# A change to a kernel

A Trainium2 kernel in Tile. Each change is traced through the code before it is run; then its result is given, and at the end why.

## The inputs

From the reference program:

~~~python
D_MODEL = 1024
BATCH = 1
SEQ = 1024
DEPTH = 1
SSM_WIDTH = D_MODEL // 4
SSM_GROUP = 16
SSM_GROUPS = SSM_WIDTH // SSM_GROUP
SSM_STATE = 64
RET_HEAD_DIM = 64
RET_WIDTH = D_MODEL // 4
RET_HEADS = RET_WIDTH // RET_HEAD_DIM
RET_CHUNK = 128
ATT_HEAD_DIM = 64
ATT_WIDTH = D_MODEL // 2
ATT_HEADS = ATT_WIDTH // ATT_HEAD_DIM
DILATED_BRANCHES = ((128, 1), (512, 4), (2048, 16))
ATT_BLOCK = 128
MIX_WIDTH = SSM_WIDTH + RET_WIDTH + ATT_WIDTH
IN_WIDTH = SSM_WIDTH + 4 * RET_WIDTH + 3 * ATT_WIDTH
D_FF = 4 * D_MODEL
DEEPNORM_ALPHA = (2 * DEPTH) ** 0.25
DEEPNORM_BETA = (8 * DEPTH) ** -0.25
LN_EPS = 1e-5
DT_MIN = 1e-3
DT_MAX = 1e-1
kernel_name = "hymba_s5_retnet_longnet_deepnorm"
_first_inputs = setup_inputs
_narrow_inputs = setup_inputs
~~~

The reference program's inputs, by name, type and shape:

~~~text
x: float32 [1, 1024, 1024]
w_in: float32 [1, 1024, 2816]
ssm_lambda_re: float32 [1, 16, 64]
ssm_lambda_im: float32 [1, 16, 64]
ssm_b_re: float32 [1, 16, 64, 16]
ssm_b_im: float32 [1, 16, 64, 16]
ssm_c_re: float32 [1, 16, 16, 64]
ssm_c_im: float32 [1, 16, 16, 64]
ssm_d: float32 [1, 256]
ssm_log_dt: float32 [1, 16]
ssm_w_glu: float32 [1, 256, 256]
ssm_b_glu: float32 [1, 256]
ssm_out_norm: float32 [1, 256]
ret_out_norm: float32 [1, 256]
attn_out_norm: float32 [1, 512]
w_out: float32 [1, 1024, 1024]
ln1_w: float32 [1, 1024]
ln1_b: float32 [1, 1024]
mlp_w1: float32 [1, 1024, 4096]
mlp_w2: float32 [1, 4096, 1024]
ln2_w: float32 [1, 1024]
ln2_b: float32 [1, 1024]
~~~

## The kernel

This version passes the check below. Parts that the changes do not touch are left out, as marked.

~~~python
import math
from contextlib import ExitStack
import numpy as np
import concourse.bass as bass
import concourse.tile as tile
from concourse import mybir
from concourse._compat import with_exitstack
from concourse.masks import make_identity
F32 = mybir.dt.float32
F32R = mybir.dt.float32r
I32 = mybir.dt.int32
AF = mybir.ActivationFunctionType
ALU = mybir.AluOpType
PSUM = bass.MemoryType.PSUM
S = 1024
D = 1024
FF = 4096
NKT = D // 128
EPS = 1e-5
ALPHA = 2.0 ** 0.25
NH = 8
NU = 32
LAG = 2
AHEAD = 2
LN2_HI = 0.693359375
LN2_LO = math.log(2.0) - LN2_HI
LOG2E = 1.0 / math.log(2.0)
MAGIC = 12582912.0
TWO_PI = 2.0 * math.pi
PI_A = 6.28125
PI_B = float(np.float32(0.0019340515136718750))
PI_C = TWO_PI - PI_A - PI_B
GELU_C = math.sqrt(2.0 / math.pi)
RET_LG = [math.log(1.0 - 2.0 ** (-5.0 - h)) for h in range(4)]
def shape_tables():
    qi = np.arange(128)[:, None]
    x = np.arange(S)[None, :]
    d = 896 + qi - x
    mult = ((d <= 128).astype(np.float64) + ((d % 4 == 0) & (d <= 512)) + (d % 16 == 0))
    ok = (d >= 0) & (mult > 0)
    lnc = np.log(np.where(ok, mult, 1.0))
    bias = np.stack([np.where(ok, 2.0 ** -(h + 1.0) * d - lnc, 1e30) for h in range(NH)])
    i = np.arange(128)
    df = i[None, :] - i[:, None]
    dm = np.stack([np.where(df >= 0, np.exp(np.maximum(df, 0) * lg), 0.0) for lg in RET_LG])
    dmat = dm.reshape(2, 2, 128, 128).transpose(2, 1, 0, 3)
    zeta = np.concatenate([np.repeat(np.exp((127.0 - i) * lg)[:, None], 64, 1) for lg in RET_LG], 1)
# ... lines 48 to 52 left out
class Clock:
    def __init__(self):
        self.t = {}
        self.done = {}
        self.psum = {}
        self.wait = {}
        self.dma = 0.0
    @staticmethod
    def span(ap):
        pitch = max(1, ap.ap[0][0])
        lo = ap.offset % pitch if ap.space != bass.MemoryType.DRAM else 0
        hi = lo + sum((n - 1) * abs(st) for st, n in list(ap.ap)[1:]) + 1
        return (ap.tensor.name, lo, hi) if ap.space != bass.MemoryType.DRAM else (ap.tensor.name, 0, 1 << 40)
    def ready(self, aps):
        r = 0.0
        for ap in aps:
            n, lo, hi = self.span(ap)
            for a, b, t in self.done.get(n, ()):
                if a < hi and b > lo:
                    r = max(r, t)
        return r
    def op(self, eng, cost, ins, out, lat=0.12):
        start = max(self.t.get(eng, 0.0), self.ready(ins))
        names = [ap.tensor.name for ap in list(ins) + list(out)]
        for n in names:
            if n in self.wait:
                start = max(start, self.wait.pop(n))
        end = start + cost
        self.t[eng] = end
        self.note(out, end + lat)
        for n in names:
            if n in self.psum:
                self.psum[n][0] = max(self.psum[n][0], end)
        return end
    def note(self, out, end):
        for ap in out:
            n, lo, hi = self.span(ap)
            keep = [d for d in self.done.get(n, ()) if not (lo <= d[0] and d[1] <= hi)]
            self.done[n] = keep + [(lo, hi, end)]
    def bank(self, ap, tag, bufs):
        q = self.psum.setdefault("#" + tag, [])
        cell = [0.0]
        q.append(cell)
        self.psum[ap.tensor.name] = cell
        if len(q) > bufs:
            self.wait[ap.tensor.name] = q.pop(0)[0] + 0.1
class Engine:
    def __init__(self, eng, name, clock):
        self.eng, self.name, self.clock = eng, name, clock
    def cost(self, m, out, ins, kw):
        n = int(np.prod(out.shape[1:]))
        if self.name == "act":
            return 0.2 + 0.00083 * n + (0.28 if kw.get("accum_out") is not None else 0.0)
        if self.name == "pool":
            if kw.get("op") == ALU.pow:
                return 0.13 + 0.15 * n
            return 0.13 + 0.0021 * n
        if m == "reciprocal":
            return 0.1 + 0.0063 * n
        fast = m in ("tensor_copy", "tensor_scalar", "tensor_scalar_mul", "tensor_scalar_add") and ins[0].space != PSUM
        return 0.1 + (0.00052 if fast else 0.00104) * n
    def __getattr__(self, m):
        fn = getattr(self.eng, m)
        def call(*a, **kw):
            r = fn(*a, **kw)
            is_ap = lambda v: hasattr(v, "tensor") and hasattr(v, "offset")
            out = [v for k, v in kw.items() if k in ("out", "accum_out") and is_ap(v)]
            ins = [v for k, v in kw.items() if k not in ("out", "accum_out") and is_ap(v)]
            pos = [v for v in a if is_ap(v)]
            if "out" not in kw:
                out.insert(0, pos.pop(0))
            ins = pos + ins
            c = self.clock
            if m == "dma_start":
                q = c.op(self.name, 0.06 if self.name == "sp" else 1.0, [], [])
                c.dma = max(c.dma, q, c.ready(ins)) + int(np.prod(out[0].shape)) * 4 / 330e3
                c.note(out, c.dma + 2.0)
            else:
                c.op(self.name, self.cost(m, out[0], ins or out, kw), ins, out)
            return r
        return call
class Stream:
    def __init__(self, clock):
        self.clock = clock
        self.flags = set()
        self.parts = []
    def add(self, gen, first=False):
        self.parts.insert(0 if first else len(self.parts), [gen, None])
    def when(self, part):
        w = part[1]
        if isinstance(w, str):
            return 0.0 if w in self.flags else None
        return self.clock.ready(w) if w else 0.0
    def advance(self):
        now = self.clock.t.get("pe", 0.0) + 0.05
        best = None
        for part in self.parts:
            r = self.when(part)
            if r is None:
                continue
            r = max(r, now)
            if best is None or r < best[0] - 1e-9:
                best = (r, part)
        if best is None:
            raise RuntimeError("waiting for %s" % [q[1] for q in self.parts])
        part = best[1]
        try:
            part[1] = next(part[0])
        except StopIteration:
            self.parts.remove(part)
    def until(self, *flags):
        while not all(n in self.flags for n in flags):
            self.advance()
@with_exitstack
def trunk_kernel(ctx: ExitStack, tc: tile.TileContext, t_in, out):
    nc = tc.nc
    clock = Clock()
    pe, act, dve, pool, sp = (Engine(e, n, clock) for e, n in (
        (nc.tensor, "pe"), (nc.scalar, "act"), (nc.vector, "dve"), (nc.gpsimd, "pool"), (nc.sync, "sp")))
    G = lambda n: t_in[n]
    x_d = G("x")[0]
    w_in = G("w_in")[0]
    w_out = G("w_out")[0]
    w1_d = G("mlp_w1")[0]
    w2_d = G("mlp_w2")[0]
    out_d = out[0]
    ctx.enter_context(tc.manual_schedule())
    cst = ctx.enter_context(tc.tile_pool(name="cst", bufs=1))
    bigp = ctx.enter_context(tc.tile_pool(name="bigp", bufs=1))
    up = ctx.enter_context(tc.tile_pool(name="up", bufs=NU))
    hp = ctx.enter_context(tc.tile_pool(name="hp", bufs=4))
    sm = ctx.enter_context(tc.tile_pool(name="sm", bufs=2))
    pp = ctx.enter_context(tc.tile_pool(name="pp", bufs=8, space=PSUM))
    dram = ctx.enter_context(tc.tile_pool(name="dram", bufs=1, space=bass.MemoryType.DRAM))
    mix_d = dram.tile([8, 128, S], F32, name="mix_d")
    st_ = Stream(clock)
    flag = st_.flags.add
    def U(shape, dt=F32, name="u"):
        return up.tile(shape, dt, tag="u", name=name)
    def H(shape, dt=F32, name="h"):
        return hp.tile(shape, dt, tag="h", name=name)
    def PM(shape=(128, 512)):
        t = pp.tile(list(shape), F32, tag="main", bufs=3, name="pm")
        clock.bank(t, "main", 3)
        return t
    def PS(shape=(128, 512), name="ps"):
        t = pp.tile(list(shape), F32, tag="side", bufs=5, name=name)
        clock.bank(t, "side", 5)
        return t
    def f(ap):
        return ap.bitcast(F32)
    def tt(eng, o, a, b, op):
        eng.tensor_tensor(out=o, in0=a, in1=b, op=op)
    def stt(o, a, s, b, op0, op1):
        dve.scalar_tensor_tensor(out=o, in0=a, scalar=s, in1=b, op0=op0, op1=op1)
    def tsc(o, a, s1, s2, op0, op1):
        dve.tensor_scalar(out=o, in0=a, scalar1=s1, scalar2=s2, op0=op0, op1=op1)
    M, A_, SUB = ALU.mult, ALU.add, ALU.subtract
    def mm(ps, a, b, start, stop):
        n = int(np.prod(b.shape[1:]))
        nc.tensor.matmul(ps, a, b, start=start, stop=stop)
        clock.op("pe", max(0.112, n * 0.000415) if a.dtype == F32R else max(0.21, n * 0.00166), [a, b], [ps])
    def tr(ps, a, idn):
        nc.tensor.transpose(ps, a, idn)
        clock.op("pe", 0.108, [a], [ps])
    def mm3(ps, ah, al, bh, bl, first, last):
        mm(ps, ah, bh, first, False)
        mm(ps, ah, bl, False, False)
        mm(ps, al, bh, False, last)
    ident = cst.tile([128, 128], F32, name="ident")
    make_identity(nc, ident)
    ones = cst.tile([128, 128], F32, name="ones")
    pool.memset(ones, 1.0)
    nhalf = cst.tile([128, 1], F32, name="nhalf")
    pool.memset(nhalf, -0.5)
    cols = cst.tile([128, 24], F32, name="cols")
    rss = cols[:, 16:24]
    retw, ssmw, bglu, attw = cols[:, 0:2], cols[:, 2:4], cols[:, 4:6], cols[:, 8:12]
    def w_dma(src, shape):
        raw = U(shape, name="wraw")
        sp.dma_start(out=raw, in_=src)
        return raw
    def w_split(raw, shape, hi=None, lo=None, eng=None, scale=None):
        hi = U(shape, F32R, "whi") if hi is None else hi
        lo = U(shape, F32R, "wlo") if lo is None else lo
        if scale is not None:
            act.activation(hi, raw, AF.Copy, scale=scale)
            stt(lo, raw, scale, f(hi), M, SUB)
        else:
            act.copy(hi, raw)
            tt(eng or pool, lo, raw, f(hi), SUB)
        return hi, lo
    def kp_view(src):
        return src.rearrange("(k p) c -> p k c", p=128)
    def units_chunk(c0):
        return [(kp_view(w_in[a * 512:(a + 1) * 512, c0:c0 + 256]), [128, 4, 256]) for a in range(2)]
    def units_tile(src, c0):
        return [(kp_view(src[:, c0:c0 + 128]), [128, NKT, 128])]
    XA = bigp.tile([128, NKT, S], F32R, tag="A", name="XA")
    XB = bigp.tile([128, NKT, S], F32R, tag="B", name="XB")
    def split_tokens(src, hi, lo):
        for a in range(2):
            ps = PS((128, 4, 128), "ps_x")
            for i in range(4):
                k = 4 * a + i
                tr(ps[:, i], src[:, k * 128:(k + 1) * 128], ident)
            h = hi(a)
            act.copy(h, ps)
            tt(dve, lo(a), ps, f(h), SUB)
    def split_x(t):
        split_tokens(xts[t], lambda a: XA[:, 4 * a:4 * a + 4, t * 128:(t + 1) * 128],
                     lambda a: XB[:, 4 * a:4 * a + 4, t * 128:(t + 1) * 128])
    def tm_groups(hl, evac, pre=None):
        for tp in range(4):
            ps = PM((128, 2, 256))
            for i in range(2):
                t = 2 * tp + i
                tok = slice(t * 128, (t + 1) * 128)
                if pre:
                    yield from pre(t)
                for k in range(NKT):
                    wh, wl = hl[k // 4]
                    yield [XB[:, k, tok], wl]
                    mm3(ps[:, i], XA[:, k, tok], XB[:, k, tok], wh[:, k % 4], wl[:, k % 4], k == 0, k == NKT - 1)
            evac(tp, ps)
    def fm_groups(hl, evac):
        wh, wl = hl[0]
        for th in range(2):
            ps = PM()
            tok = slice(th * 512, (th + 1) * 512)
            for k in range(NKT):
                yield [wl]
                mm3(ps, wh[:, k], wl[:, k], XA[:, k, tok], XB[:, k, tok], k == 0, k == NKT - 1)
            evac(th, ps)
    def u_groups(hl, evac):
        for jp in range(4):
            ps = PM((128, 2, 256))
            for i in range(2):
                j = 2 * jp + i
                for k in range(NKT):
                    wh, wl = hl[k // 4]
                    yield [wl]
                    mm3(ps[:, i], XA[:, k, j::8], XB[:, k, j::8], wh[:, k % 4], wl[:, k % 4], k == 0, k == NKT - 1)
            evac(jp, ps)
    def dense(jobs):
        raws, hls = {}, {}
        def dma(j):
            if j < len(jobs):
                raws[j] = [w_dma(*u) for u in jobs[j][0]]
        def split(j):
            if j < len(jobs):
                hls[j] = [w_split(r, u[1]) for r, u in zip(raws.pop(j), jobs[j][0])]
# ... lines 305 to 318 left out
    T = {}
    def ev_rv(tp, ps):
        if tp == 0:
            T["rv"] = [U([128, 4, 256], name=f"rv{a}") for a in range(2)]
        act.copy(T["rv"][tp // 2][:, 2 * (tp % 2):2 * (tp % 2) + 2], ps)
    def ev_rg(tp, ps):
        if tp == 0:
            T["sg"] = [U([128, 4, 256], name=f"sg{a}") for a in range(2)]
        th = H([128, 2, 256], name="rgth")
        act.activation(th, ps, AF.Tanh, scale=0.5)
        stt(T["sg"][tp // 2][:, 2 * (tp % 2):2 * (tp % 2) + 2], th, 1.0, ps, A_, M)
    def ev_rq(p):
        def g(th, ps):
            if th == 0:
                T["rq", p] = U([128, S], name=f"rq{p}")
                T["rqx", p] = U([128, S], name=f"rqx{p}")
            act.copy(T["rq", p][:, th * 512:(th + 1) * 512], ps)
            tt(dve, T["rqx", p][:, th * 512:(th + 1) * 512].rearrange("p (n q) -> p n q", q=128),
               ps.rearrange("p (n q) -> p n q", q=128),
               xiT[:, p:p + 1, :].to_broadcast([128, 4, 128]), M)
        return g
    def ev_rk(p):
        def g(th, ps):
            if th == 0:
                T["rk", p] = U([128, S], name=f"rk{p}")
            act.mul(T["rk", p][:, th * 512:(th + 1) * 512], ps, 0.125)
        return g
    def ev_u(jp, ps):
        if jp == 0:
            T["u2"] = [U([128, 8, 128], name=f"u2{a}") for a in range(2)]
        for a in range(2):
            act.copy(T["u2"][a].rearrange("p g (j h) -> p j g h", j=8)[:, 2 * jp:2 * jp + 2],
                     ps.rearrange("p j (g h) -> p j g h", g=16)[:, :, 8 * a:8 * a + 8])
    def ev_av(c):
        def g(tp, ps):
            if c == 0:
                if tp == 0:
                    T["V", 0] = [U([128, 2, 4, 2, 64], F32R, "v") for _ in range(4)]
                hi, lo = (T["V", 0][tp][:, :, :, s] for s in range(2))
                pv = ps.rearrange("p t (h d) -> p t h d", h=4)
                act.copy(hi, pv)
                tt(dve, lo, pv, f(hi), SUB)
            else:
                if tp == 0:
                    T["V1"] = [U([128, 4, 256], name="v1") for _ in range(2)]
                act.copy(T["V1"][tp // 2][:, 2 * (tp % 2):2 * (tp % 2) + 2], ps)
        return g
    def ev_qk(p, kind, scale):
        def g(th, ps):
            if th == 0:
                T[kind, p] = U([128, S], name=kind)
            act.mul(T[kind, p][:, th * 512:(th + 1) * 512], ps, scale)
        return g
    xts = []
    def load_x(t):
        xt = U([128, D], name="xt")
        for a in range(2):
            sp.dma_start(out=xt[:, a * 512:(a + 1) * 512], in_=x_d[t * 128:(t + 1) * 128, a * 512:(a + 1) * 512])
        xts.append(xt)
    load_x(0)
    def rv_groups(hl):
        def pre(t):
            for u in ((0, 1) if t == 0 else (t + 1,) if t < 7 else ()):
                yield [xts[u]]
                split_x(u)
                if u + 4 < 8:
                    load_x(u + 4)
        return tm_groups(hl, ev_rv, pre)
# ... lines 387 to 393 left out
    def qk_jobs(p):
        return [(units_tile(w_in, 1280 + 128 * p), lambda hl: fm_groups(hl, ev_qk(p, "aq", -0.125)), None),
                (units_tile(w_in, 1792 + 128 * p), lambda hl: fm_groups(hl, ev_qk(p, "ak", 1.0)), f"qk{p}")]
# ... lines 397 to 407 left out
    sp.dma_start(out=tabs, in_=G("c_tabs"))
    def small_loads():
        dq = pool
        dq.dma_start(out=retw, in_=G("ret_out_norm")[0].rearrange("(k p) -> p k", p=128))
        dq.dma_start(out=ssmw, in_=G("ssm_out_norm")[0].rearrange("(k p) -> p k", p=128))
        dq.dma_start(out=bglu, in_=G("ssm_b_glu")[0].rearrange("(k p) -> p k", p=128))
        dq.dma_start(out=attw, in_=G("attn_out_norm")[0].rearrange("(k p) -> p k", p=128))
    cut = [U([128, S], name="par"), 0]
    def carve(*shape, rows=128):
        n = int(np.prod(shape))
        if cut[1] + n > S:
            cut[:] = [U([128, S], name="par"), 0]
        v = cut[0][:rows, cut[1]:cut[1] + n]
        cut[1] += n
        names = "abcd"[:len(shape)]
        if len(shape) > 1:
            v = v.rearrange(f"p ({' '.join(names)}) -> p {' '.join(names)}", **dict(zip(names, shape)))
        return v
    def ssm_params():
# ... lines 427 to 433 left out
        for dst, src in ((bre, "ssm_b_re"), (bim, "ssm_b_im")):
# ... lines 435 to 437 left out
        for ri, src in enumerate(("ssm_c_re", "ssm_c_im")):
# ... lines 439 to 448 left out
        ps = PS((128, 3, 8), "ps_prm")
# ... lines 450 to 457 left out
        def dexp(o, x):
            tsc(w_r, x, -87.0, 88.0, ALU.max, ALU.min)
            tsc(w_n, w_r, LOG2E, MAGIC, M, A_)
            dve.tensor_scalar_add(w_n, w_n, -MAGIC)
            stt(w_r, w_n, -LN2_HI, w_r, M, A_)
            stt(w_r, w_n, -LN2_LO, w_r, M, A_)
            dve.tensor_scalar_mul(w_q, w_r, 1.0 / 40320)
            for k in (5040.0, 720.0, 120.0, 24.0, 6.0, 2.0, 1.0):
                stt(w_q, w_q, 1.0 / k, w_r, A_, M)
            tsc(w_e, w_n, 127.0, float(1 << 23), A_, M)
            dve.tensor_copy(w_i, w_e)
            stt(o, w_q, 1.0, w_i.bitcast(F32), A_, M)
# ... lines 470 to 493 left out
        for _ in range(2):
# ... lines 495 to 497 left out
        PR, PI = carve(9, 8), carve(9, 8)
# ... lines 499 to 503 left out
        def cpow(orr, oi, ar, ai, br, bi, n):
            a_r, a_i = (v.unsqueeze(1).to_broadcast([128, n, 8]) for v in (ar, ai))
            tt(dve, wp1[:, :n], br, a_r, M)
            tt(dve, wp2[:, :n], bi, a_i, M)
            tt(dve, orr, wp1[:, :n], wp2[:, :n], SUB)
            tt(dve, wp1[:, :n], br, a_i, M)
            tt(dve, wp2[:, :n], bi, a_r, M)
            tt(dve, oi, wp1[:, :n], wp2[:, :n], A_)
# ... lines 512 to 539 left out
        QR, QI = carve(12, 8), carve(12, 8)
# ... lines 541 to 551 left out
        V = [U([128, 8, 8, 16], name=f"V{i}") for i in range(2)]
        vw = U([128, 8, 8, 16], name="vw")
        def cmul(o_r, o_i, pr, pi, br, bi, w, op_r, op_i):
            tt(dve, o_r, pr, br, M)
            tt(dve, w, pi, bi, M)
            tt(dve, o_r, o_r, w, op_r)
            tt(dve, o_i, pr, bi, M)
            tt(dve, w, pi, br, M)
            tt(dve, o_i, o_i, w, op_i)
        def pw(k):
            return (v[:, k].unsqueeze(2).to_broadcast([128, 8, 16]) for v in (PR, PI))
# ... lines 563 to 573 left out
        C = carve(2, 8, 16)
        ps = PS((128, 2, 128), "ps_c")
# ... lines 576 to 587 left out
        for ri, src in enumerate((bbr, bbi)):
# ... lines 589 to 619 left out
    def ssm():
# ... lines 621 to 623 left out
        QR, QI = T.pop("Q")
        UT = [U([128, 8, 128], name=f"UT{a}") for a in range(2)]
# ... lines 626 to 632 left out
        X = [U([128, 8, 16, 8], name=f"X{ri}") for ri in range(2)]
# ... lines 634 to 645 left out
        def cstep(dr, di, sr, si, qr, qi, n):
            q_r, q_i = (v.unsqueeze(2).to_broadcast([128, 8, n]) for v in (qr, qi))
            a, b, c, d = (w[:, :, :n] for w in w4)
            tt(dve, a, sr, q_r, M)
            tt(dve, b, si, q_i, M)
            tt(dve, c, sr, q_i, M)
            tt(dve, d, si, q_r, M)
            tt(dve, a, a, b, SUB)
            tt(dve, c, c, d, A_)
            tt(dve, dr, dr, a, A_)
            tt(dve, di, di, c, A_)
# ... lines 657 to 660 left out
        CR = [carve(8, 16) for ri in range(2)]
# ... lines 662 to 712 left out
        sp.dma_start(out=wg, in_=kp_view(G("ssm_w_glu")[0]))
# ... lines 714 to 742 left out
        ps = PS((128, 8, 64), "ps_rs")
# ... lines 744 to 749 left out
    def retention():
# ... lines 751 to 754 left out
        R = [U([128, 4, 2, 128], name=f"R{a}") for a in range(2)]
# ... lines 756 to 758 left out
        for np_ in range(4):
# ... lines 760 to 809 left out
            mv = sm.tile([128, 2, 4, 2], F32, name="mv")
            for i in range(2):
                for h in range(4):
                    st = sm.tile([128, 6], F32, bufs=4, name="st")
                    dve.bn_stats(st, po[:, i, h * 64:(h + 1) * 64])
                    dve.bn_aggr(mv[:, i, h], st)
            rst = sm.tile([128, 2, 4], F32, name="rst")
# ... lines 817 to 837 left out
        for n in ("rv", "sg", ("rq", 0), ("rq", 1), ("rqx", 0), ("rqx", 1), ("rk", 0), ("rk", 1)):
            T.pop(n)
        flag("ret")
    SQ = cst.tile([128, S], F32, name="SQ")
    def attention():
        stk = {}
        def stack(h):
            p, e = h // 2, h % 2
            b, ob = slice(64 * e, 64 * e + 64), slice(64 - 64 * e, 128 - 64 * e)
            aq, ak = T["aq", p], T["ak", p]
            Qs, KH = U([128, S], F32R, "Qs"), U([128, S], F32R, "KH")
            if e == 0:
                T["KL", p] = U([128, S], F32R, "KL")
            KL = T["KL", p] if e == 0 else T.pop(("KL", p))
            act.copy(Qs[b], aq[b])
            tt(pool, Qs[ob], aq[b], f(Qs[b]), SUB)
            act.copy(KH[b], ak[b])
            dve.tensor_copy(KH[ob], f(KH[b]))
            tt(pool, KL[b], ak[b], f(KH[b]), SUB)
            bias = U([128, S], name="abias")
            sp.dma_start(out=bias, in_=G("c_bias")[h])
            stk[h] = (Qs, KH, KL, bias)
        def scores():
            i_ = 0
            for h in range(NH):
                if h == 0:
                    yield "qk0"
                    stack(0)
                Qs, KH, KL, bias = stk.pop(h)
                b = slice(64 * (h % 2), 64 * (h % 2) + 64)
                for m in range(4):
                    if i_ >= 2:
                        yield f"val{i_ - 2}"
                    Pn = []
                    for i in range(2):
                        qb = 2 * m + i
                        n = (qb + 1) * 128
                        q = slice(qb * 128, (qb + 1) * 128)
                        s = U([128, S], name="s")
                        mn = sm.tile([128, 2], F32, bufs=6, name="mn")
                        for c0 in range(0, n, 512):
                            c1 = min(n, c0 + 512)
                            yield [Qs, KL, KH, bias]
                            ps = PS(name="ps_s")
                            mm(ps[:, :c1 - c0], Qs[:, q], KH[:, c0:c1], True, False)
                            mm(ps[:, :c1 - c0], Qs[b, q], KL[b, c0:c1], False, True)
                            off = (7 - qb) * 128
                            dve.tensor_tensor_reduce(
                                out=s[:, c0:c1], in0=ps[:, :c1 - c0], in1=bias[:, off + c0:off + c1], scale=1.0,
                                scalar=3e38 if c0 == 0 else mn[:, 0:1], op0=ALU.add, op1=ALU.min,
                                accum_out=mn[:, c0 // 512:c0 // 512 + 1])
                        Pn.append((s, mn, n))
                    for s, mn, n in Pn:
                        c = (n - 1) // 512
                        yield [mn]
                        l = sm.tile([128, 2], F32, bufs=6, name="l")
                        act.activation(s[:, :n], s[:, :n], AF.Exp, scale=-1.0, bias=mn[:, c:c + 1], accum_out=l[:, 0:1])
                        yield [l]
                        dve.reciprocal(l[:, 1:2], l[:, 0:1])
                        dve.tensor_scalar_mul(s[:, :n], s[:, :n], l[:, 1:2])
                    T["P", i_] = [v[0] for v in Pn]
                    flag(f"P{i_}")
                    i_ += 1
                    if m == AHEAD and h + 1 < NH:
                        if h % 2:
                            yield f"qk{h // 2 + 1}"
                        stack(h + 1)
        def values():
            pend = []
            def pv():
                pt, po, i_, h, m, kp = pend.pop(0)
                p, e = h // 2, h % 2
                V = T["V", h // 4]
                yield [pt]
                for kb in range(2):
                    q0 = 128 * kb if kp == m else 0
                    v = V[kp][:, kb, h % 4].rearrange("p s d -> p (s d)")
                    mm(po[:, q0:256], v, pt[:, 0, kb, q0:], kp == 0 and kb == 0, False)
                    mm(po[:, q0:256], v, pt[:, 1, kb, q0:], False, kp == m and kb == 1)
                if kp < m:
                    return
                b = slice(64 * e, 64 * e + 64)
                c = slice(m * 256, (m + 1) * 256)
                if m == 0 and e == 0:
                    T["mix"] = U([128, S], name="mixp")
                vl = H([64, 256], name="vl")
                act.copy(vl, po[64:128, :256])
                tt(dve, T["mix"][b, c], po[:64, :256], vl, A_)
                yield [T["mix"][:, c]]
                if h < 2:
                    act.activation(SQ[b, c], T["mix"][b, c], AF.Square)
                else:
                    sqt = H([128, 256], name="sqt")
                    act.activation(sqt[b], T["mix"][b, c], AF.Square)
                    tt(pool, SQ[b, c], SQ[b, c], sqt[b], A_)
                if e == 1 and m == 3:
                    pool.dma_start(out=mix_d[4 + p], in_=T.pop("mix"))
            for i_ in range(4 * NH):
                h, m = i_ // 4, i_ % 4
                if i_ == 16:
                    yield "av1"
                    while pend:
                        yield from pv()
                    T["V", 1] = [U([128, 2, 4, 2, 64], F32R, "v") for _ in range(4)]
                    for a in range(4):
                        hi, lo = (T["V", 1][a][:, :, :, s] for s in range(2))
                        src = T["V1"][a // 2][:, 2 * (a % 2):2 * (a % 2) + 2].rearrange("p t (h d) -> p t h d", h=4)
                        act.copy(hi, src)
                        tt(pool, lo, src, f(hi), SUB)
                    T.pop("V1")
                yield f"P{i_}"
                Pn = T.pop(("P", i_))
                po = None
                for kp in range(m + 1):
                    yield Pn
                    ps = PS((128, 2, 256), "ps_pt")
                    for i in range(2):
                        for kb in range(2):
                            if kp == m and kb > i:
                                continue
                            tr(ps[:, kb, i * 128:(i + 1) * 128],
# ... lines 959 to 970 left out
                    if kp == m:
                        flag(f"val{i_}")
                    if len(pend) >= LAG:
                        yield from pv()
                    pend.append((pt, po, i_, h, m, kp))
            while pend:
                yield from pv()
            flag("att")
        return values(), scores()
    st_.add(retention())
    st_.add(ssm())
    for g in attention():
        st_.add(g)
    st_.add(ssm_params())
    st_.add(main)
    st_.until("ret", "ssm", "qk3")
    def row_bc(name):
        t = U([128, D], name="lnrow")
        sp.dma_start(out=t, in_=G(name)[0:1].to_broadcast([128, D]))
        return t
    def layer_norm(v, w, b_, last=False):
        st = sm.tile([128, 2, 6], F32, name="lnst")
        for a in range(2):
            dve.bn_stats(st[:, a], v[:, a * 512:(a + 1) * 512])
        mv = sm.tile([128, 2], F32, name="lnmv")
        dve.bn_aggr(mv, st)
        r = sm.tile([128, 1], F32, name="lnr")
        dve.tensor_scalar_add(r, mv[:, 1:2], EPS)
        tt(pool, r, r, nhalf, ALU.pow)
        tsc(v, v, mv[:, 0:1], r, SUB, M)
        tt(dve, v, v, w, M)
        tt(dve if last else pool, v, v, b_, A_)
    MB = bigp.tile([128, 8, S], F32R, tag="A", name="MB")
    WB = bigp.tile([128, 8, D], F32R, tag="B", name="WB")
    for t_ in (MB, WB):
        clock.wait[t_.tensor.name] = clock.t["pe"]
    x1 = []
    def out_b():
        for k in range(4):
            raw = w_dma(w_out[k * 128:(k + 1) * 128, :], [128, D])
            w_split(raw, None, WB[:, k], WB[:, 4 + k])
            raw = w_dma(mix_d[k], [128, S])
            w_split(raw, None, MB[:, k], MB[:, 4 + k], dve)
            yield
        for t in range(8):
            tok = slice(t * 128, (t + 1) * 128)
            xr = w_dma(x_d[tok, :], [128, D])
            v = U([128, D], name="x1")
            for dh in range(2):
                c = slice(dh * 512, (dh + 1) * 512)
                for g in range(2):
                    ps = PM()
                    for k in (2 - 2 * g, 3 - 2 * g):
                        yield [MB[:, 4 + k], WB[:, 4 + k]]
                        mm3(ps, MB[:, k, tok], MB[:, 4 + k, tok], WB[:, k, c], WB[:, 4 + k, c], k % 2 == 0, k % 2 == 1)
                    if g == 0:
                        stt(v[:, c], xr[:, c], ALPHA, ps, M, A_)
                    else:
                        stt(v[:, c], ps, rss[:, t:t + 1], v[:, c], M, A_)
            x1.append(v)
        flag("outb")
    st_.add(out_b())
    st_.until("att", "outb")
    wa, ma = [], []
    for k in range(4):
        wa.append(w_split(w_dma(w_out[(4 + k) * 128:(5 + k) * 128, :], [128, D]), [128, D]))
        ma.append(w_split(w_dma(mix_d[4 + k], [128, S]), [128, S], scale=attw[:, k:k + 1]))
    l1w, l1b = row_bc("ln1_w"), row_bc("ln1_b")
    XT = [None, None]
    for t in range(8):
        tok = slice(t * 128, (t + 1) * 128)
        psr = PS(name="ps_r")
        mm(psr[:, 0:2], SQ[:, tok], ones[:, 0:2], True, True)
        rt = sm.tile([128, 1], F32, name="rt")
        tsc(rt, psr[:, 0:1], 1.0 / 512, EPS, M, A_)
        tt(pool, rt, rt, nhalf, ALU.pow)
        v = x1[t]
        for dh in range(2):
            c = slice(dh * 512, (dh + 1) * 512)
            ps = PM()
            for k in range(4):
                mm3(ps, ma[k][0][:, tok], ma[k][1][:, tok], wa[k][0][:, c], wa[k][1][:, c], k == 0, k == 3)
            stt(v[:, c], ps, rt, v[:, c], M, A_)
        layer_norm(v, l1w, l1b)
        if t > 0:
            put_x1(t - 1)
        def put_x1(t):
            if XT[t // 4] is None:
                XT[t // 4] = bigp.tile([128, 2, NKT, 512], F32R, tag="BA"[t // 4], name=f"XT{t // 4}")
            hx, tk = XT[t // 4], slice((t % 4) * 128, (t % 4 + 1) * 128)
            split_tokens(x1[t], lambda a: hx[:, 0, 4 * a:4 * a + 4, tk], lambda a: hx[:, 1, 4 * a:4 * a + 4, tk])
    put_x1(7)
    NG = FF // 256
    raws, hls = {}, {}
    def m_dma(g):
        if g < NG:
            raws[g] = ([w_dma(*units_tile(w1_d, (2 * g + i) * 128)[0]) for i in range(2)] +
                       [w_dma(w2_d[(2 * g + i) * 128:(2 * g + i + 1) * 128, :], [128, D]) for i in range(2)])
    def m_split(g):
        if g < NG:
            r = raws.pop(g)
            hls[g] = ([w_split(v, [128, NKT, 128]) for v in r[:2]], [w_split(v, [128, D]) for v in r[2:]])
    m_dma(0)
    m_split(0)
    l2w, l2b = row_bc("ln2_w"), row_bc("ln2_b")
    hs = {}
    def up_proj(g):
        ws = hls[g][0]
        hs[g] = [[None, None], [None, None]]
        for th in range(2):
            for i in range(2):
                ps = PM()
                wh, wl = ws[i]
                for k in range(NKT):
                    mm3(ps, wh[:, k], wl[:, k], XT[th][:, 0, k], XT[th][:, 1, k], k == 0, k == NKT - 1)
                r = H([128, 512], name="relu")
                act.activation(r, ps, AF.Relu)
                tt(dve, r, r, r, M)
                hh = U([128, 2, 512], F32R, "hh")
                act.copy(hh[:, 0], r)
                tt(pool, hh[:, 1], r, f(hh[:, 0]), SUB)
                hs[g][th][i] = hh
                yield
    def down_proj(g):
        w2s, hg = hls.pop(g)[1], hs.pop(g)
        for t in range(8):
            tk = slice((t % 4) * 128, (t % 4 + 1) * 128)
            for dh in range(2):
                c = slice(dh * 512, (dh + 1) * 512)
                ps = PS(name="ps_2")
                for i in range(2):
                    hh = hg[t // 4][i]
                    mm3(ps, hh[:, 0, tk], hh[:, 1, tk], w2s[i][0][:, c], w2s[i][1][:, c], i == 0, i == 1)
                if g == 0:
                    stt(x1[t][:, c], x1[t][:, c], ALPHA, ps, M, A_)
                else:
                    tt(dve, x1[t][:, c], x1[t][:, c], ps, A_)
            if g == NG - 1:
                layer_norm(x1[t], l2w, l2b, last=True)
                sp.dma_start(out=out_d[t * 128:(t + 1) * 128, :], in_=x1[t])
            if t % 2:
                yield
    for g in range(NG + 1):
        a = up_proj(g) if g < NG else iter(())
        b = down_proj(g - 1) if g else iter(())
        m_dma(g + 1)
        for i in range(4):
            next(a, None)
            if i == 1:
                m_split(g + 1)
            next(b, None)
        for _ in a:
            pass
        for _ in b:
            pass
_INS = ["x", "w_in", "ssm_lambda_re", "ssm_lambda_im", "ssm_b_re", "ssm_b_im", "ssm_c_re", "ssm_c_im",
        "ssm_d", "ssm_log_dt", "ssm_w_glu", "ssm_b_glu", "ssm_out_norm", "ret_out_norm", "attn_out_norm",
        "w_out", "ln1_w", "ln1_b", "mlp_w1", "mlp_w2", "ln2_w", "ln2_b"]
def kernel(**inputs):
    import concourse.bacc as bacc
    from concourse.bass_utils import run_bass_kernel_spmd
    nc = bacc.Bacc("TRN2", target_bir_lowering=False, num_devices=1)
    arrays, t_in = {}, {}
    src = {n: np.ascontiguousarray(inputs[n]) for n in _INS}
    src.update(shape_tables())
    for n, a in src.items():
        arrays["in_" + n] = a
        t_in[n] = nc.dram_tensor("in_" + n, a.shape, mybir.dt.from_np(a.dtype), kind="ExternalInput").ap()
    out = nc.dram_tensor("out_0", (1, S, D), F32, kind="ExternalOutput").ap()
    with tile.TileContext(nc) as tc:
        trunk_kernel(tc, t_in, out)
    r = run_bass_kernel_spmd(nc, [arrays], core_ids=[0])
    return r.results[0]["out_0"]
~~~

## The check

Each version is built for the chip and then run in the instruction-level simulator with its race detector on. The run must end, and the outputs must be finite and agree with the reference within bounds. A version can fail by a data race, a semaphore race, a deadlock, NaN or inf, wrong values, a read of memory that it has not written, or a refusal by the build. The simulator fills memory that was never written with NaN and refuses most reads of bytes that still belong to an earlier tile. Tile gives a tile its slot at its first write; tiles of one tag take their slots in the order in which the code first writes them, while other ready work may be reordered; a deadlock over slots is found when the kernel is built. The race detector takes semaphore waits and drains, with what follows from them, as order. Queue order serves between TensorE's matmuls and transposes, except in the row-tile case below; on another engine it does not order a compute instruction's write after an earlier compute instruction's read, whatever the distance. It also counts as data races, when nothing orders them, two engines on one PSUM bank and 32-partition quadrant, reads included; two matmuls from different row tiles of one tiling mode into one bank and quadrant; and two Pool instructions in which different Q7 cores both read or both write the same 16 partitions, the cores being counted from each operand's start partition. A wait on an engine's compute instruction covers its earlier compute instructions. Most reads of SBUF or PSUM bytes last written under another tensor's name are refused, padding included.

## Change 1, to the kernel above

~~~diff
--- before.py
+++ after.py
@@ -21,7 +21,8 @@
 NH = 8
 NU = 32
 LAG = 2
-AHEAD = 2
+SEQ = [(h, m) for h in range(6) for m in range(4)] + [(h, m) for m in range(4) for h in (6, 7)]
+MARGIN = 0.3
 LN2_HI = 0.693359375
 LN2_LO = math.log(2.0) - LN2_HI
 LOG2E = 1.0 / math.log(2.0)
@@ -100,7 +101,7 @@
     def __init__(self, eng, name, clock):
         self.eng, self.name, self.clock = eng, name, clock
     def cost(self, m, out, ins, kw):
-        n = int(np.prod(out.shape[1:]))
+        n = max(int(np.prod(v.shape[1:])) for v in [out] + ins[:1])
         if self.name == "act":
             return 0.2 + 0.00083 * n + (0.28 if kw.get("accum_out") is not None else 0.0)
         if self.name == "pool":
@@ -110,7 +111,7 @@
         if m == "reciprocal":
             return 0.1 + 0.0063 * n
         fast = m in ("tensor_copy", "tensor_scalar", "tensor_scalar_mul", "tensor_scalar_add") and ins[0].space != PSUM
-        return 0.1 + (0.00052 if fast else 0.00104) * n
+        return (0.18 if n < 100 else 0.1) + (0.00052 if fast else 0.00104) * n
     def __getattr__(self, m):
         fn = getattr(self.eng, m)
         def call(*a, **kw):
@@ -142,7 +143,7 @@
         w = part[1]
         if isinstance(w, str):
             return 0.0 if w in self.flags else None
-        return self.clock.ready(w) if w else 0.0
+        return self.clock.ready(w) + MARGIN if w else 0.0
     def advance(self):
         now = self.clock.t.get("pe", 0.0) + 0.05
         best = None
@@ -250,18 +251,17 @@
         return [(kp_view(src[:, c0:c0 + 128]), [128, NKT, 128])]
     XA = bigp.tile([128, NKT, S], F32R, tag="A", name="XA")
     XB = bigp.tile([128, NKT, S], F32R, tag="B", name="XB")
-    def split_tokens(src, hi, lo):
+    def split_half(src, a, hi, lo):
+        ps = PS((128, 4, 128), "ps_x")
+        for i in range(4):
+            k = 4 * a + i
+            tr(ps[:, i], src[:, k * 128:(k + 1) * 128], ident)
+        act.copy(hi, ps)
+        tt(dve, lo, ps, f(hi), SUB)
+    def split_x(t):
+        tok = slice(t * 128, (t + 1) * 128)
         for a in range(2):
-            ps = PS((128, 4, 128), "ps_x")
-            for i in range(4):
-                k = 4 * a + i
-                tr(ps[:, i], src[:, k * 128:(k + 1) * 128], ident)
-            h = hi(a)
-            act.copy(h, ps)
-            tt(dve, lo(a), ps, f(h), SUB)
-    def split_x(t):
-        split_tokens(xts[t], lambda a: XA[:, 4 * a:4 * a + 4, t * 128:(t + 1) * 128],
-                     lambda a: XB[:, 4 * a:4 * a + 4, t * 128:(t + 1) * 128])
+            split_half(xts[t], a, XA[:, 4 * a:4 * a + 4, tok], XB[:, 4 * a:4 * a + 4, tok])
     def tm_groups(hl, evac, pre=None):
         for tp in range(4):
             ps = PM((128, 2, 256))
@@ -858,14 +858,11 @@
             sp.dma_start(out=bias, in_=G("c_bias")[h])
             stk[h] = (Qs, KH, KL, bias)
         def scores():
-            i_ = 0
-            for h in range(NH):
-                if h == 0:
-                    yield "qk0"
-                    stack(0)
-                Qs, KH, KL, bias = stk.pop(h)
-                b = slice(64 * (h % 2), 64 * (h % 2) + 64)
-                for m in range(4):
+            yield "qk0"
+            stack(0)
+            for i_, (h, m) in enumerate(SEQ):
+                    Qs, KH, KL, bias = stk[h]
+                    b = slice(64 * (h % 2), 64 * (h % 2) + 64)
                     if i_ >= 2:
                         yield f"val{i_ - 2}"
                     Pn = []
@@ -897,11 +894,10 @@
                         dve.tensor_scalar_mul(s[:, :n], s[:, :n], l[:, 1:2])
                     T["P", i_] = [v[0] for v in Pn]
                     flag(f"P{i_}")
-                    i_ += 1
-                    if m == AHEAD and h + 1 < NH:
-                        if h % 2:
-                            yield f"qk{h // 2 + 1}"
-                        stack(h + 1)
+                    for j, _ in SEQ[i_ + 1:i_ + 3]:
+                        if j not in stk:
+                            yield f"qk{j // 2}"
+                            stack(j)
         def values():
             pend = []
             def pv():
@@ -930,10 +926,11 @@
                     sqt = H([128, 256], name="sqt")
                     act.activation(sqt[b], T["mix"][b, c], AF.Square)
                     tt(pool, SQ[b, c], SQ[b, c], sqt[b], A_)
-                if e == 1 and m == 3:
-                    pool.dma_start(out=mix_d[4 + p], in_=T.pop("mix"))
-            for i_ in range(4 * NH):
-                h, m = i_ // 4, i_ % 4
+                if e == 1 and p == 3:
+                    flag(f"mix{m}")
+                elif e == 1 and m == 3:
+                    pool.dma_start(out=mix_d[4 + p], in_=T["mix"])
+            for i_, (h, m) in enumerate(SEQ):
                 if i_ == 16:
                     yield "av1"
                     while pend:
@@ -988,6 +985,7 @@
         t = U([128, D], name="lnrow")
         sp.dma_start(out=t, in_=G(name)[0:1].to_broadcast([128, D]))
         return t
+    lnw = {}
     def layer_norm(v, w, b_, last=False):
         st = sm.tile([128, 2, 6], F32, name="lnst")
         for a in range(2):
@@ -997,25 +995,36 @@
         r = sm.tile([128, 1], F32, name="lnr")
         dve.tensor_scalar_add(r, mv[:, 1:2], EPS)
         tt(pool, r, r, nhalf, ALU.pow)
+        yield [r]
         tsc(v, v, mv[:, 0:1], r, SUB, M)
         tt(dve, v, v, w, M)
         tt(dve if last else pool, v, v, b_, A_)
-    MB = bigp.tile([128, 8, S], F32R, tag="A", name="MB")
-    WB = bigp.tile([128, 8, D], F32R, tag="B", name="WB")
-    for t_ in (MB, WB):
-        clock.wait[t_.tensor.name] = clock.t["pe"]
+    def big(tag, shape, name):
+        t = bigp.tile(shape, F32R, tag=tag, name=name)
+        clock.wait[t.tensor.name] = clock.t["pe"] + 0.1
+        return t
     x1 = []
+    wa = {}
     def out_b():
-        for k in range(4):
-            raw = w_dma(w_out[k * 128:(k + 1) * 128, :], [128, D])
-            w_split(raw, None, WB[:, k], WB[:, 4 + k])
-            raw = w_dma(mix_d[k], [128, S])
-            w_split(raw, None, MB[:, k], MB[:, 4 + k], dve)
-            yield
+        MB, WB = big("A", [128, 8, S], "MB"), big("B", [128, 8, D], "WB")
+        raws = {}
+        order = [(s_, k) for k in (2, 3, 0, 1) for s_ in (0, 1)]
+        def get(i):
+            if i < len(order):
+                s_, k = order[i]
+                raws[i] = w_dma(mix_d[k] if s_ else w_out[k * 128:(k + 1) * 128, :], [128, D])
+        get(0)
+        get(1)
+        for i, (s_, k) in enumerate(order):
+            yield [raws[i]]
+            dst = MB if s_ else WB
+            w_split(raws.pop(i), None, dst[:, k], dst[:, 4 + k], dve if s_ else pool)
+            get(i + 2)
+        xr = w_dma(x_d[0:128, :], [128, D])
         for t in range(8):
             tok = slice(t * 128, (t + 1) * 128)
-            xr = w_dma(x_d[tok, :], [128, D])
             v = U([128, D], name="x1")
+            nx = w_dma(x_d[(t + 1) * 128:(t + 2) * 128, :], [128, D]) if t < 7 else None
             for dh in range(2):
                 c = slice(dh * 512, (dh + 1) * 512)
                 for g in range(2):
@@ -1028,101 +1037,142 @@
                     else:
                         stt(v[:, c], ps, rss[:, t:t + 1], v[:, c], M, A_)
             x1.append(v)
+            xr = nx
         flag("outb")
-    st_.add(out_b())
-    st_.until("att", "outb")
-    wa, ma = [], []
-    for k in range(4):
-        wa.append(w_split(w_dma(w_out[(4 + k) * 128:(5 + k) * 128, :], [128, D]), [128, D]))
-        ma.append(w_split(w_dma(mix_d[4 + k], [128, S]), [128, S], scale=attw[:, k:k + 1]))
-    l1w, l1b = row_bc("ln1_w"), row_bc("ln1_b")
+    def out_a_weights():
+        yield "outb"
+        WA = big("A", [128, 8, D], "WA")
+        wa["t"] = WA
+        raw = w_dma(w_out[512:640, :], [128, D])
+        for k in range(4):
+            yield [raw]
+            nx = w_dma(w_out[(5 + k) * 128:(6 + k) * 128, :], [128, D]) if k < 3 else None
+            w_split(raw, None, WA[:, k], WA[:, 4 + k], scale=attw[:, k:k + 1])
+            raw = nx
+        flag("wa")
     XT = [None, None]
-    for t in range(8):
-        tok = slice(t * 128, (t + 1) * 128)
-        psr = PS(name="ps_r")
-        mm(psr[:, 0:2], SQ[:, tok], ones[:, 0:2], True, True)
-        rt = sm.tile([128, 1], F32, name="rt")
-        tsc(rt, psr[:, 0:1], 1.0 / 512, EPS, M, A_)
-        tt(pool, rt, rt, nhalf, ALU.pow)
+    def norm1(t):
         v = x1[t]
+        yield from layer_norm(v, lnw["ln1_w"], lnw["ln1_b"])
+        if XT[t // 4] is None:
+            XT[t // 4] = big("BA"[t // 4], [128, 2, NKT, 512], f"XT{t // 4}")
+        hx, tk = XT[t // 4], slice((t % 4) * 128, (t % 4 + 1) * 128)
+        for a in range(2):
+            yield [v]
+            split_half(v, a, hx[:, 0, 4 * a:4 * a + 4, tk], hx[:, 1, 4 * a:4 * a + 4, tk])
+        flag(f"x1T{t}")
+    def out_a():
+        yield "wa"
+        WA = wa["t"]
+        def get(m):
+            r = U([128, 3, 256], name="mraw")
+            sp.dma_start(out=r, in_=mix_d[4:7, :, m * 256:(m + 1) * 256].rearrange("k p c -> p k c"))
+            return r
+        lnw["ln1_w"], lnw["ln1_b"] = row_bc("ln1_w"), row_bc("ln1_b")
+        raw = get(0)
+        for m in range(4):
+            q = slice(m * 256, (m + 1) * 256)
+            hi, lo = U([128, 4, 256], F32R, "mah"), U([128, 4, 256], F32R, "mal")
+            yield [raw]
+            act.copy(hi[:, 0:3], raw)
+            tt(pool, lo[:, 0:3], raw, f(hi[:, 0:3]), SUB)
+            raw = get(m + 1) if m < 3 else None
+            yield f"mix{m}"
+            yield [T["mix"][:, q], SQ[:, q]]
+            act.copy(hi[:, 3], T["mix"][:, q])
+            tt(dve, lo[:, 3], T["mix"][:, q], f(hi[:, 3]), SUB)
+            psr = PS((128, 2, 256), name="ps_r")
+            for i in range(2):
+                mm(psr[:, i, 0:2], SQ[:, (2 * m + i) * 128:(2 * m + i + 1) * 128], ones[:, 0:2], True, True)
+            rt = sm.tile([128, 2], F32, name="rt")
+            tsc(rt, psr[:, :, 0], 1.0 / 512, EPS, M, A_)
+            tt(pool, rt, rt, nhalf.to_broadcast([128, 2]), ALU.pow)
+            for i in range(2):
+                t = 2 * m + i
+                v, tok = x1[t], slice(i * 128, (i + 1) * 128)
+                for dh in range(2):
+                    c = slice(dh * 512, (dh + 1) * 512)
+                    ps = PM()
+                    for k in range(4):
+                        yield [hi[:, k], lo[:, k]]
+                        mm3(ps, hi[:, k, tok], lo[:, k, tok], WA[:, k, c], WA[:, 4 + k, c], k == 0, k == 3)
+                    stt(v[:, c], ps, rt[:, i:i + 1], v[:, c], M, A_)
+                st_.add(norm1(t), True)
+        flag("outa")
+    NG = FF // 256
+    raws, hls, hs = {}, {}, {}
+    def m_dma(g, which=(0, 1)):
+        if g < NG:
+            for w in which:
+                raws[g, w] = [w_dma(*units_tile(w1_d, (2 * g + i) * 128)[0]) if w == 0 else
+                              w_dma(w2_d[(2 * g + i) * 128:(2 * g + i + 1) * 128, :], [128, D]) for i in range(2)]
+    def m_split(g, which=(0, 1)):
+        if g < NG:
+            for w in which:
+                hls[g, w] = [w_split(v, ([128, NKT, 128], [128, D])[w]) for v in raws.pop((g, w))]
+    def up_proj(g, th):
+        for i in range(2):
+            ps = PM()
+            wh, wl = hls[g, 0][i]
+            for k in range(NKT):
+                yield [wl]
+                mm3(ps, wh[:, k], wl[:, k], XT[th][:, 0, k], XT[th][:, 1, k], k == 0, k == NKT - 1)
+            r = H([128, 512], name="relu")
+            act.activation(r, ps, AF.Relu)
+            tt(dve, r, r, r, M)
+            hh = U([128, 2, 512], F32R, "hh")
+            act.copy(hh[:, 0], r)
+            tt(pool, hh[:, 1], r, f(hh[:, 0]), SUB)
+            hs[g, th, i] = hh
+    def norm2(t):
+        yield from layer_norm(x1[t], lnw["ln2_w"], lnw["ln2_b"], last=t == 7)
+        sp.dma_start(out=out_d[t * 128:(t + 1) * 128, :], in_=x1[t])
+    def down_proj(gs, t):
+        tk = slice((t % 4) * 128, (t % 4 + 1) * 128)
+        fs = [(hs[g, t // 4, i], hls[g, 1][i]) for g in gs for i in range(2)]
         for dh in range(2):
             c = slice(dh * 512, (dh + 1) * 512)
-            ps = PM()
-            for k in range(4):
-                mm3(ps, ma[k][0][:, tok], ma[k][1][:, tok], wa[k][0][:, c], wa[k][1][:, c], k == 0, k == 3)
-            stt(v[:, c], ps, rt, v[:, c], M, A_)
-        layer_norm(v, l1w, l1b)
-        if t > 0:
-            put_x1(t - 1)
-        def put_x1(t):
-            if XT[t // 4] is None:
-                XT[t // 4] = bigp.tile([128, 2, NKT, 512], F32R, tag="BA"[t // 4], name=f"XT{t // 4}")
-            hx, tk = XT[t // 4], slice((t % 4) * 128, (t % 4 + 1) * 128)
-            split_tokens(x1[t], lambda a: hx[:, 0, 4 * a:4 * a + 4, tk], lambda a: hx[:, 1, 4 * a:4 * a + 4, tk])
-    put_x1(7)
-    NG = FF // 256
-    raws, hls = {}, {}
-    def m_dma(g):
-        if g < NG:
-            raws[g] = ([w_dma(*units_tile(w1_d, (2 * g + i) * 128)[0]) for i in range(2)] +
-                       [w_dma(w2_d[(2 * g + i) * 128:(2 * g + i + 1) * 128, :], [128, D]) for i in range(2)])
-    def m_split(g):
-        if g < NG:
-            r = raws.pop(g)
-            hls[g] = ([w_split(v, [128, NKT, 128]) for v in r[:2]], [w_split(v, [128, D]) for v in r[2:]])
-    m_dma(0)
-    m_split(0)
-    l2w, l2b = row_bc("ln2_w"), row_bc("ln2_b")
-    hs = {}
-    def up_proj(g):
-        ws = hls[g][0]
-        hs[g] = [[None, None], [None, None]]
-        for th in range(2):
-            for i in range(2):
-                ps = PM()
-                wh, wl = ws[i]
-                for k in range(NKT):
-                    mm3(ps, wh[:, k], wl[:, k], XT[th][:, 0, k], XT[th][:, 1, k], k == 0, k == NKT - 1)
-                r = H([128, 512], name="relu")
-                act.activation(r, ps, AF.Relu)
-                tt(dve, r, r, r, M)
-                hh = U([128, 2, 512], F32R, "hh")
-                act.copy(hh[:, 0], r)
-                tt(pool, hh[:, 1], r, f(hh[:, 0]), SUB)
-                hs[g][th][i] = hh
-                yield
-    def down_proj(g):
-        w2s, hg = hls.pop(g)[1], hs.pop(g)
+            ps = PS(name="ps_2")
+            for j, (hh, (wh, wl)) in enumerate(fs):
+                yield [hh, wl]
+                mm3(ps, hh[:, 0, tk], hh[:, 1, tk], wh[:, c], wl[:, c], j == 0, j == len(fs) - 1)
+            if gs[0] == 0:
+                stt(x1[t][:, c], x1[t][:, c], ALPHA, ps, M, A_)
+            else:
+                tt(dve, x1[t][:, c], x1[t][:, c], ps, A_)
+        if gs[-1] == NG - 1:
+            st_.add(norm2(t), True)
+    def mlp():
+        yield f"P{len(SEQ) - 1}"
+        m_dma(0, (0,))
+        m_split(0, (0,))
+        yield "x1T3"
+        yield from up_proj(0, 0)
+        yield "att"
+        m_dma(0, (1,))
+        m_dma(1)
+        m_split(0, (1,))
+        yield "x1T7"
+        m_split(1)
+        yield from up_proj(0, 1)
+        for g in range(NG - 2):
+            m_dma(g + 2)
+            steps = [up_proj(g + 1, 0), up_proj(g + 1, 1)]
+            for t in range(8):
+                if t % 4 == 0:
+                    yield from steps[t // 4]
+                if t == 4:
+                    m_split(g + 2)
+                yield from down_proj([g], t)
+        lnw["ln2_w"], lnw["ln2_b"] = row_bc("ln2_w"), row_bc("ln2_b")
+        yield from up_proj(NG - 1, 0)
+        yield from up_proj(NG - 1, 1)
         for t in range(8):
-            tk = slice((t % 4) * 128, (t % 4 + 1) * 128)
-            for dh in range(2):
-                c = slice(dh * 512, (dh + 1) * 512)
-                ps = PS(name="ps_2")
-                for i in range(2):
-                    hh = hg[t // 4][i]
-                    mm3(ps, hh[:, 0, tk], hh[:, 1, tk], w2s[i][0][:, c], w2s[i][1][:, c], i == 0, i == 1)
-                if g == 0:
-                    stt(x1[t][:, c], x1[t][:, c], ALPHA, ps, M, A_)
-                else:
-                    tt(dve, x1[t][:, c], x1[t][:, c], ps, A_)
-            if g == NG - 1:
-                layer_norm(x1[t], l2w, l2b, last=True)
-                sp.dma_start(out=out_d[t * 128:(t + 1) * 128, :], in_=x1[t])
-            if t % 2:
-                yield
-    for g in range(NG + 1):
-        a = up_proj(g) if g < NG else iter(())
-        b = down_proj(g - 1) if g else iter(())
-        m_dma(g + 1)
-        for i in range(4):
-            next(a, None)
-            if i == 1:
-                m_split(g + 1)
-            next(b, None)
-        for _ in a:
-            pass
-        for _ in b:
-            pass
+            yield from down_proj([NG - 2, NG - 1], t)
+    for part in (out_a_weights(), out_b(), out_a(), mlp()):
+        st_.add(part)
+    while st_.parts:
+        st_.advance()
 _INS = ["x", "w_in", "ssm_lambda_re", "ssm_lambda_im", "ssm_b_re", "ssm_b_im", "ssm_c_re", "ssm_c_im",
         "ssm_d", "ssm_log_dt", "ssm_w_glu", "ssm_b_glu", "ssm_out_norm", "ret_out_norm", "attn_out_norm",
         "w_out", "ln1_w", "ln1_b", "mlp_w1", "mlp_w2", "ln2_w", "ln2_b"]
~~~

### Trace

1. Hunks in order.
- Constants: `AHEAD` goes; `SEQ` (24 items for heads 0 to 5, then heads 6 and 7 interleaved by m) and `MARGIN` arrive.
- Python cost model and `when`: emission times only.
- `split_tokens` becomes `split_half`; tag "side", writes to `XA`/`XB`.
- `scores`/`values` walk `SEQ`; `stk` is not popped; flags `mix{m}` for pair 3; the DMA to `mix_d[7]` goes.
- `layer_norm` becomes a generator.
- `big` makes bigp tiles; `out_b` reorders k and prefetches.
- `out_a_weights` fills `WA`, bigp tag "A"; `norm1`/`out_a` are concurrent parts.
- MLP parts: `up_proj(g, th)`, `down_proj(gs, t)`, last two groups joined.

2. `SEQ`. Items 0 to 23 are (0,0)..(5,3); 24 to 31 are (6,0),(7,0),(6,1),(7,1),..,(7,3). Does each head get stacked before use? At item 2 (0,2) the slice `SEQ[3:5]` is (0,3),(1,0), so `stack(1)` follows `qk0`. At item 22 it holds (5,3),(6,0): `stack(6)`. At item 23 it holds (6,0),(7,0): `stack(7)`, after 6, so `T["KL", 3]` exists to be popped. At 31 the slice is empty. The order holds.

3. `KL` is shared by heads 6 and 7: `KL[b]` uses partitions 0..63 for e=0 and 64..127 for e=1. `stack(7)` writes only the upper half, so scores of head 6 keep theirs.

4. Accumulators of interleaved heads. `T["mix"]` is made when m == 0 and e == 0, at (6,0); (7,0) writes `mix[64:128]`. `flag(f"mix{m}")` comes with e == 1 and p == 3, after both halves of column block m. `pend` is FIFO, so head 6's `pv` precedes. `SQ` gets both halves before the flag too. For pairs 0 to 2 the DMA now reads `T["mix"]` without a pop; the next pair assigns a new tile.
`out_a` reads `mix_d[4:7]`, written by those three DMAs in earlier code. `mix_d` is a Tile DRAM tile, so the read waits for their completion.

5. Operands. `rt` is `[128, 2]` from `psr[:, :, 0]`, one PSUM input on VectorE. The `pow` on Pool reads SBUF only. `psr[:, i, 0:2]` are two fp32 matmuls with start=True in one bank. The Trainium skill's PSUM page says such a start clears the written bits, not the data, over bank and quadrants; neither result accumulates further, so both stand. `WA` is scaled by `attw[:, k]` on the contraction rows instead of the mix rows: the same product. In `out_a`, `hi[:, 3]` matches `WA[:, 3]`.

6. `up` slots, 32 of 4 KiB. MLP middle trip: `x1` 8, `hls[g,1]` 4, `hls[g+1]` 8, `hs[g]` 4, raws 4: 28; `up_proj(g+1, 0)` gives 30; at t == 4 two `hs` tiles and later four w1 tiles are dead, then `m_split(g+2)` peaks at 31. Last trip: 24 plus two `lnrow` plus four `hh` is 30. That fits. The overlap of attention with `out_a` also depends on left-out lines for `pt`; by an estimate it is near 32, and it is not relied on.

7. MLP coverage. `range(14)` gives `down_proj([0])`..`([13])`, then [14, 15] jointly; `up_proj` runs for 0, then g+1 = 1..14, then 15. Each group is counted once; `gs[0] == 0` applies ALPHA once per t. `norm2` parts are drained by `while st_.parts`.

8. bigp tags, one slot each. Tag "A": `XA`, `MB`, `WA`, then `XT1`, since `"BA"[t // 4]` is "A" for t of 4 or more. Tag "B": `XB`, `WB`, `XT0`.
`MB` to `WA`: `yield "outb"` puts `WA`'s first write after every `MB` read. `WB` to `XT0`: `out_a` waits for "wa", which follows "outb", so `WB`'s last read is already issued. Both close.

9. `WA` to `XT1`. Is `WA`'s last read issued before `XT1`'s first write? `WA` is read by
`mm3(ps, hi[:, k, tok], lo[:, k, tok], WA[:, k, c], WA[:, 4 + k, c], ...)`
for t = 0..7. `st_.add(norm1(t), True)` sits inside that loop: after t = 4 (m = 2, i = 0) `norm1(4)` goes to the front of the parts, while `out_a` still owes t = 5, 6, 7. `norm1(4)` creates `XT[1]` after the norm and writes it by `act.copy(hi, ps)` in `split_half`.

10. Could the emitter happen to finish `out_a` first? `advance` takes the earliest-ready part, and the front one on a tie. `norm1(4)` yields twice before that copy. By the cost model: two `bn_stats` near 0.6 µs each, small ops and the pow give `r` near 2 µs; then about 0.6 and 1.2 on DVE and 2.3 on Pool, with margins near 7 µs in all. Each remaining t of `out_a` is 2 × 4 × 3 = 24 F32R matmuls of 0.21 µs, about 5 µs, so t = 5, 6, 7 need 15 µs at least, and t = 6 also waits for "mix3" and new splits. Once `norm1(4)`'s time is at or before `now`, it is picked. No flag ties it to "outa". Its copy is thus issued before t = 7's matmuls, and probably before some of t = 6's.

11. Consequence. `manual_schedule` suggests that the emitted order is kept. The copy into `XT1` needs slot "A", held by `WA` until its t = 7 reads. Those TensorE reads fill a PM bank that rotates among three, evacuated by DVE. Right behind the ACT copy, DVE has `tt(dve, lo, ps, f(hi), SUB)`, which waits for `hi`. ACT holds later copies as well, and ScalarE and VectorE queues are strict FIFO by the Trainium skill's TensorE page. Later `stt` evacuations and `hi[:, 3]` copies stand behind the stalled ones, so `WA`'s last reads cannot all be reached. In allocation order alone, a first write wanting the slot comes ahead of the readers that would free it. That is a cycle over slots.

12. Weighing. Sequencing, head sharing, PSUM starts and the MLP slot counts hold. `XT1` claiming tag "A" while `WA` has reads still to be issued is met at build on the expected emission, ahead of any value comparison. The forecast is a deadlock over the bigp slot; the remaining doubt is the exact emission timing and the left-out lines.

Verdict before the run: it deadlocks (chance of passing: 15 in 100).

### Result

The version deadlocked.

~~~text
DeadlockException: Deadlock detected!
Tile XT1_5868 (needed by I-5921, InstTensorCopy from kernel.py::118) is waiting for a slot of tag 'A' of pool 'bigp' (bufs=1); all of that tag's slots are held by WA_4922.
If the tiles on a line above must be live at the same time, raise bufs= for their tag or give some of them another tag.
  line 1190, in kernel: with tile.TileContext(nc) as tc:
~~~

## Trying a fix

Steps 9 and 10 found it: `XT1_5868`, first written by I-5921, needs the one slot of tag 'A', which `WA_4922` holds for reads not yet emitted. `norm1` must wait for "outa" before making `XT1`; `mlp` must then wait for every transposed tile, not the last number.

~~~diff
--- before.py
+++ after.py
@@ -1055,4 +1055,6 @@
         v = x1[t]
         yield from layer_norm(v, lnw["ln1_w"], lnw["ln1_b"])
+        if t >= 4:
+            yield "outa"
         if XT[t // 4] is None:
             XT[t // 4] = big("BA"[t // 4], [128, 2, NKT, 512], f"XT{t // 4}")
@@ -1147,5 +1149,6 @@
         m_dma(0, (0,))
         m_split(0, (0,))
-        yield "x1T3"
+        for t in range(4):
+            yield f"x1T{t}"
         yield from up_proj(0, 0)
         yield "att"
@@ -1153,5 +1156,6 @@
         m_dma(1)
         m_split(0, (1,))
-        yield "x1T7"
+        for t in range(4, 8):
+            yield f"x1T{t}"
         m_split(1)
         yield from up_proj(0, 1)
~~~

Flag "outa" is set after the last `WA` matmul is emitted, and `out_a` needs nothing from `norm1`, so the wait closes without a new cycle. Parts added in front may resume in reverse order; the eight flags keep `up_proj` behind all writes of its half. The statistics tiles are read before the new wait. What remains is a hidden fault over `up` slots, near 32 while attention ends, or over the two `lnr` slots. Chance of passing: 77 in 100.

The patched version produced NaN or inf.

~~~text
NonfiniteError: mix_d_77 has 32768 nan elements, 33.33333333333333%
~~~

### A second try, on top of the first

The first fault is gone: the version builds, and a fault it hid now shows. The message counts 32768 NaN elements in `mix_d_77`, 33.33 percent of what was read. `get` reads `mix_d[4:7]` over 256 columns: 3 × 128 × 256 = 98304 elements, so one of three slices, 128 × 256 = 32768, was never written. `out_a` calls `get(0)` once "wa" is set, which follows only "outb". Slice 6 is stored in `pv` for p = 2 at e = 1, m = 3, the item (5, 3), number 23; the part may emit the read earlier. Tile orders a read only after writes already in the program, and `yield f"mix{m}"` comes after the read. Step 4 took the stores as earlier code. The store must set a flag that `out_a` awaits before any `get`; stores 4 and 5 precede it.

~~~diff
--- before.py
+++ after.py
@@ -931,4 +931,5 @@
                 elif e == 1 and m == 3:
                     pool.dma_start(out=mix_d[4 + p], in_=T["mix"])
+                    flag(f"mixd{p}")
             for i_, (h, m) in enumerate(SEQ):
                 if i_ == 16:
@@ -1066,4 +1067,5 @@
     def out_a():
         yield "wa"
+        yield "mixd2"
         WA = wa["t"]
         def get(m):
~~~

Flag "mixd2" is set after the third store is emitted, so all four `get` calls follow the stores and Tile makes each wait for the data. Attention needs nothing from `out_a`, so no cycle arises. The wait stands before the two `lnrow` tiles and `mraw`, so those tiles are taken no earlier relative to attention. The shifted emission may still bring out a slot fault in `up` or `lnr`, or a wrong value that the NaN hid. Chance of passing: 82 in 100.

The patched version passed the check.

The run confirms that both waits together suffice; the patched version was not run on a chip. The patch cures both faults. The first try expected a remaining fault over slots; the one that showed was over data. The copies into `XT1` had to follow the last read of `WA`, and `get(0)` had to follow pair 2's store, so those waits hold back what the rules require. The `row_bc` loads wait without need. They could stand before that wait, but would then take two `up` slots earlier, which was not tested. The need of the waits for all eight `x1T` flags is not proven.

## Why change 1 failed

Two rules decide the case. By the stated Tile rules a tile takes its slot at its first write, so, where `manual_schedule` keeps the emitted order and the last use of a single slot's holder would stand behind that write or depend on work that does, that last use must be emitted first. Before the change the weights `wa` lived in tag "u", and tag "A" was held by `MB`, whose reads ended before `st_.until("att", "outb")` returned.

The second rule concerns data: Tile derives the dependence of a read from writes already emitted, so a read emitted ahead of its producer waits for nothing. Before the change `st_.until("att", "outb")` also stood ahead of every load of `mix_d[4 + k]`, so each store was already in the program. The change replaced that one barrier by flags, and the flags covered neither the reuse of tag "A" by `XT1` nor the stores of pairs 0 to 2.

With the first fault mended, the second let the build finish, and in the simulator the load read memory ahead of the store.

On a chip. The build stops while the instructions are being ordered, so no program exists and nothing reaches a chip.

The trace in hindsight. Steps 9 and 10 decided the first fault: the shared slot, then `norm1(4)` started with three token tiles owed. Their sums recount correctly: 2 × 4 × 3 = 24 matmuls at about 0.21 µs, near 5.1 µs per t. The result settles the doubt of step 10 about emission timing.

Step 4 is false in "written by those three DMAs in earlier code" and in its conclusion that the read waits for their completion, and the second run shows it: `get(0)` was reached before a store had been emitted. The step took the place of lines in the source for the order of emission. Step 12 repeats the error where it says that the sequencing holds.

Step 11 rested on a guess that `manual_schedule` keeps emitted order; the message fits it. Step 6 left the overlap of attention with `out_a` open, because it depends on the left-out `pt` lines. The patched version built, so the slots suffice in its order of emission.

To carry over. When a sequential program is split into concurrently emitted parts, check two things across the parts: that, where `manual_schedule` keeps the emitted order and the last use of the tile whose slot a new tile needs would otherwise stand behind the new tile's first write or depend on work that does, that first write is emitted only after that last use, and that each read is emitted only after the write that it needs. A flag is one way to secure either order.
